# A change to a kernel

A Trainium2 kernel in raw Bass. Each change is traced through the code before it is run; then its result is given, and at the end why.

## The inputs

From the reference program:

~~~python
D_MODEL = 1024
BATCH = 1
SEQ = 256
DEPTH = 2
CHUNK = 64
HEAD_DIM = 64
H_A = 8
LEFT_CHUNKS = 8
REL_MAX = 256
H_B = 4
H_C = 8
H_IDX = 4
D_IDX = 64
TOPK_MAX = 256
H_X = 4
MEM_LEN = 256
D_FF = -(-8 * D_MODEL // (3 * 256)) * 256
QB = 128
ROPE_THETA = 10000.0
EPS = 1e-6
W_A = H_A * HEAD_DIM
W_B = H_B * 2 * HEAD_DIM
W_C = H_C * HEAD_DIM
IN_SPLITS = (W_A, W_A, W_A, W_B, W_B, W_B, W_C, W_C, W_C, H_IDX * D_IDX, D_IDX, H_IDX, 3 * D_MODEL)
N_IN = 3 * W_A + 3 * W_B + 3 * W_C + H_IDX * D_IDX + D_IDX + H_IDX + 3 * D_MODEL
REL_TABLE = CHUNK + REL_MAX
GRID_W = 64
CTX_LEN = 256
N_MOD = 9
RMS_EPS = 1e-6
GN_EPS = 1e-6
D_FF_2 = 2816
NA_HEADS = 8
NA_HEAD_DIM = 64
NA_WIDTH = NA_HEADS * NA_HEAD_DIM
WIN_R = 8
WIN_C = 16
HY_WIDTH = D_MODEL - NA_WIDTH
HY_BANDS = 8
HY_EMB = 1 + 2 * HY_BANDS
HY_ORDER = 64
HY_TARGET = 1e-2
HY_FAST_PCT = 0.3
HY_SLOW_PCT = 1.5
EVEN_IN = 3 * NA_WIDTH + 3 * HY_WIDTH
EVEN_CAT = NA_WIDTH + HY_WIDTH
RET_HEADS = 4
RET_CHUNK = 128
def setup_inputs(seed=0):
    out = dict(first_inputs(seed))
    for name, value in second_inputs(seed + 1).items():
        if name != "x":
            out[name + "_2"] = value
    return out
def setup_inputs(seed=0):
    import zlib
    import numpy as np
    out = dict(_drawn_inputs(seed))
    spreads = {}
    factors = {'norm_cross': 5.578,
     'mem_norm': 3.863,
     'na_q_gain_2': 8.0,
     'na_k_gain_2': 8.0,
     'na_rpb_2': 37.042,
     'hy_conv_b_2': 8.0,
     'hy_fb1_2': 7.221,
     'hy_fb2_2': 8.0,
     'hy_fb3_2': 5.084,
     'hy_freq_2': 8.0}
    for name, (base, spread) in spreads.items():
        noise = np.random.default_rng([zlib.crc32(name.encode()), seed]).standard_normal(out[name].shape)
        drawn = base * np.exp(spread * noise) if base else spread * noise
        out[name] = jnp.asarray(drawn.astype(out[name].dtype))
    for name, factor in factors.items():
        out[name] = (out[name] * factor).astype(out[name].dtype)
    return out
~~~

## The kernel

This version passes the check below. Parts that the changes do not touch are left out, as marked.

~~~python
import math
from contextlib import ExitStack
import numpy as np
import concourse.bass as bass
from concourse import mybir
F32 = mybir.dt.float32
F32R = mybir.dt.float32r
ALU = mybir.AluOpType
ACT = mybir.ActivationFunctionType
AX_X = mybir.AxisListType.X
P = 128
NT = 256
# ... lines 13 to 18 left out
OFF_QI, OFF_KI, OFF_WI, OFF_G = 4608, 4864, 4928, 4932
def column_layout():
    at, n = {}, 0
# ... lines 22 to 27 left out
        at[name] = n
# ... lines 29 to 44 left out
    pick = np.zeros((128, 12), f32)
# ... lines 46 to 51 left out
    pick = np.arange(128) % 32
# ... lines 53 to 55 left out
    pick = np.arange(128) % 64
    parts = []
# ... lines 58 to 83 left out
SEMS = ("pe", "dve", "act", "pool")
LOADS = ("x", "cols", "base", "rope", "mem", "rel0", "rel1", "lam0", "lam1", "ctx", "namask", "rpb", "dft", "win",
         "emb", "fw1", "fw2", "fw3", "fw4", "axial", "decay", "out")
PROJ, ROT, STAT, MODB = (0, 1, 2, 3), (4, 5), 5, 7
BESIDE = ((3, 4), (5,), (6,))
ONE, TWO = (((3,), (4,)), (5,), (6,)), (((3, 1), (4, 2)), (5, 0), (6,))
# ... lines 90 to 96 stand in the diff
BIAS = 14472
OTP = {"a": (17544, 18568), "b": (19592, 20616), "c": (21640, 22664)}
OB32 = 4096
# ... lines 100 to 110 stand in the diff
class Counts:
    def __init__(self):
        self.at = {}
        self.final = False
        self.bank = {}
        self.before = {}
# ... lines 117 to 126 left out
        for i, (_, _, nk, _, _) in enumerate(self.blocks):
# ... lines 128 to 134 left out
        self.bank[fill] = b
        self.before[fill] = self.held.get(b)
# ... lines 137 to 150 left out
        self.AR, self.name, self.h, self.l, self.n, self.T = AR, name, hi, lo, n, T
        self.waited, self.norm = set(), None
    def hi(self, c, a=0, b=None):
        return self.AR[:, self.h + c * self.T + a:self.h + c * self.T + (self.T if b is None else b)]
    def lo(self, c, a=0, b=None):
# ... lines 156 to 159 left out
    def __init__(self, name, off, n, size, step=None):
        self.name, self.off, self.n, self.size, self.step = name, off, n, size, size if step is None else step
        self.k = 0
    def get(self):
        k = self.k
        self.k += 1
        return k, self.off + (k % self.n) * self.step
    def freed(self, k):
        return ("free", self.name, k)
    def earlier(self, k):
        return ("free", self.name, k - self.n) if k >= self.n else None
def k_groups(k0, k1, n=4):
    return [(k, min(n, k1 - k)) for k in range(k0, k1, n)]
def run(*gens):
# ... lines 174 to 179 stand in the diff
class Engine:
    name = None
    def __init__(self, K, io, mem, banks, sems, e):
        self.K, self.io, self.mem, self.banks, self.sems, self.e = K, io, mem, banks, sems, e
        self.A, self.AR, self.X, self.small = mem["A"], mem["AR"], mem["X"], mem["small"]
# ... lines 185 to 190 left out
        self.mod_step, self.fences, self.paces, self.second = 0, 0, 0, 0
        self.filler = self.modulations()
        self.known = None
    def mark(self, *events, on=None, by=1):
        on = on or self.name
        n = self.K.n.get(on, 0) + by
        self.K.n[on] = n
        for v in events:
            if self.K.final and self.K.at.get(v) != (on, n):
                raise ValueError(f"{v} is not where the walk before had it")
            self.K.at[v] = (on, n)
        return self.sems[on], by
    def after(self, event):
        if self.K.final and event not in self.K.at:
            raise ValueError(f"nothing signals {event}")
        on, n = self.K.at.get(event, ("pe", 1))
        return self.sems[on], n
    def own(self):
        return self.sems[self.name], self.K.n.get(self.name, 0)
    def bank(self, fill):
        return self.banks[self.K.bank.get(fill, 0)]
# ... lines 212 to 218 left out
    def pair(self, name, hi, lo, n, T):
# ... lines 220 to 235 stand in the diff
            f()
    def pipeline(self, units, filler=None, per=0.0, newest_first=False, side=None):
        live, units, owed = [], list(units), 0.0
        while units or live:
            new = [units.pop(0)] if units else []
# ... lines 241 to 256 stand in the diff
            next(self.filler, None)
# ... lines 258 to 282 left out
    def project_t(self, name, src, n0, ncols, x, evacuate=None, c0=0, c1=None, a=0, b=None, group=PROJ, row0=0, wide=512, hurry=False):
        c1 = x.n if c1 is None else c1
        for b0, n, k0, nk, _ in self.take_blocks(src, n0, ncols, x.n, c0, c1, row0, wide):
            last = b0 + n == ncols and k0 + nk == c1
# ... lines 287 to 295 stand in the diff
                yield
    def project_n(self, name, src, n0, ncols, x, toks, evacuate=None, group=PROJ):
        for b0, n, k0, nk, _ in self.take_blocks(src, n0, ncols, x.n, 0, x.n, 0, 512):
# ... lines 299 to 304 stand in the diff
                yield
# ... lines 306 to 362 left out
    def layer_one(self, l, h, memory, keep_memory):
        h = self.mixing(l, h, memory, keep_memory)
        qx, hi, lo = 4096, 5120, 5632
# ... lines 366 to 368 left out
        ox.parts = lambda c: []
        rings = self.pair_rings(("x", l), PAIR_C, 3, 2, 256)
        units = []
# ... lines 372 to 383 left out
        hid = self.pair(("hid", l), 4096, 9728, 22, NT)
        run(self.swiglu_in(("gu", l), self.io["w_gu"][l], h, hid, 0, 22, 15360, 8))
        nn, ready = self.norm(("mix", l), NORM1, NT), None
        if l == 1:
            self.fence(("act",))
# ... lines 389 to 395 stand in the diff
            h = self.H1("h mix 1")
            self.next_norm(nn, self.xl, h, gain=self.cl("norm_mix", 8, 8))
# ... lines 398 to 407 left out
        N = self.norm(which, 17544 + s * 1536, NT)
# ... lines 409 to 411 left out
        N = self.half_norm("context")
# ... lines 413 to 419 left out
    def swiglu_in(self, name, w, x, hid, f0, f1, tmp, n_tmp, half=2816):
        bufs = self.ring((name, "th"), tmp, n_tmp, x.T)
# ... lines 422 to 425 left out
            def gate(m, f):
                kept[m] = k, o = bufs.get()
                self.silu(f, self.A[:, o:o + x.T], bufs, k, x.T)
            def up(m, f, b0=b0):
                k, o = kept[m]
                c = b0 // P + m - f0
                self.gated(f, self.A[:, o:o + x.T], bufs, k, hid, c, x.T)
                if late:
                    late.pop()()
                late.append(lambda: self.gated_low(self.A[:, o:o + x.T], bufs, k, hid, c))
# ... lines 436 to 438 left out
    def mixing(self, l, h, memory, keep_memory):
        A, AR, w_in = self.A, self.AR, self.io["w_in"][l]
# ... lines 441 to 450 left out
        proj = {}
        for br in "abc":
            f = plain if br == "a" else rotary
            o = OFF_Q[br]
            how = {"group": PROJ} if br == "a" else {"group": FEW, "wide": 256}
            proj[br] = chain([] if br == "a" else self.project_t(("q" + br, l), w_in, o, 512, h, f(QKV[br][0], 0.125), **how),
                             self.project_t(("k" + br, l), w_in, o + 512, 512, h, f(QKV[br][1]), **how),
# ... lines 458 to 464 stand in the diff
        self.catch_up()
        if keep_memory is not None:
            keep_memory()
        self.fence()
        self.fence(("act",))
# ... lines 470 to 476 stand in the diff
                for t in range(2):
                    nk = P * (t + 1)
                    s_ = r * NT + t * P
                    if br == "a":
                        bo = 0 if t == 0 else 128
                        add, ready = A[:, BIAS + r * 768:BIAS + (r + 1) * 768].rearrange("p (h k) -> p h k", h=2)[:, :, bo:bo + nk], ("bias", l)
                    else:
                        add, ready = self.mask(t).unsqueeze(1).broadcast_to((P, 2, nk)), ("mask", l, t)
# ... lines 485 to 523 stand in the diff
        self.next_norm(nc_, self.xl, h, gain=self.cl("norm_cross", 8 * l, 8))
# ... lines 525 to 534 left out
    def even(self, i, h, N):
        A, AR, w = self.A, self.AR, self.io["even_in_2"][0]
# ... lines 537 to 541 left out
        QA, KA, VA, X0, X1, VV = 8192, 10240, 12288, 14336, 16384, 18432
        BI = 20480
        run(self.project_t("q na", w, 0, 512, h, lambda m, f: self.normed(f, A[:, QA + m * 512:QA + (m + 1) * 512], self.stat("q gain", 1), sqb, rsb)))
        run(self.project_t("k na", w, 512, 512, h, lambda m, f: self.normed(f, A[:, KA + m * 512:KA + (m + 1) * 512], self.cl("k_gain"), sqb, rsb)))
        run(self.project_n("v na", w, 1024, 512, h, 4, lambda nb, m, f: self.keep(f, A[:, VA + m * 512:VA + (m + 1) * 512], m % 2)))
# ... lines 547 to 553 stand in the diff
            for t in range(4):
                k0, nk = (0, 512) if t < 2 else (256, 256)
                s_ = r * 512 + t * P
                units.append(self.attention(
                    ("na", r, t), A[:, QA + s_:QA + s_ + P], A[:, KA + r * 512 + k0:KA + r * 512 + 512], nk,
# ... lines 559 to 572 stand in the diff
        cat2 = self.pair("cat2", X0, X1, 4, 512)
        ctb = self.ring("ct", 6144, 2, NT)
        both = self.pair("both", 0, 0, 8, 512)
        both.hi = lambda c, a=0, b=None: AR[:, QA + c * 512:QA + (c + 1) * 512] if c < 4 else cat2.hi(c - 4)
# ... lines 577 to 590 stand in the diff
    def filter_chain(self):
        for _ in range(11):
# ... lines 593 to 610 left out
    def odd(self, i, h, N):
        A, AR, w = self.A, self.AR, self.io["ret_in_2"][0]
        QR, KR, VR, SG = 8192, 10240, 14336, 22528
# ... lines 614 to 619 left out
        gb = self.ring("gate r", SG + 4096, 2, 256)
# ... lines 621 to 625 left out
        rings = self.ring("at", 5632, 8, 256), self.ring("ob", 0, 2, 512), self.ring("yb", 7680, 2, 512, step=SG + 4096 - 7680)
# ... lines 627 to 631 left out
        out.parts = lambda c: [("ret", c // 4)]
# ... lines 633 to 636 left out
    def second_block(self):
        self.second = 1
        self.await_context()
        N = self.norm("second", NORM2, 512)
        for i in range(2):
# ... lines 642 to 655 left out
            T = 512 if i == 0 else NT
            h = self.pair(("h b", i), 0, 4096, 8, T)
            self.next_norm(N, self.x3[:, :, 0:T], h, mod=(i, 2))
            N = self.norm("third", NORM2, 512) if i == 0 else None
            self.ffn(i, 8, io["ffn_b_in_2"][i], io["ffn_b_out_2"][i], h, N)
    def modulation(self, i, j):
        while self.groups_done() < 3 * i + j + 1:
            next(self.filler)
        self.fence(("dve",), ("act",))
        self.gains(i, j)
    def norm(self, name, off, T):
        A = self.A
# ... lines 668 to 670 left out
    def add_x(self, scale, N):
        return lambda m, f: (self.add_x_out(f, m, scale), N is not None and self.norm_feed(N, m, self.xl[:, m, :], ("x", f)))
# ... lines 673 to 684 stand in the diff
        kp, op = pb.get()
# ... lines 686 to 693 left out
        kt, ot = ptb.get()
# ... lines 695 to 703 stand in the diff
        q, k, v = QKV["b"]
        nk, name, A = P * (t + 1), ("b", l, hd, t), self.A
        self.diff_scores(name, [A[c * 64:c * 64 + 64, q + hd * NT + t * P:q + hd * NT + (t + 1) * P] for c in range(2)],
                         [A[c * 64:c * 64 + 64, k + hd * NT:k + hd * NT + nk] for c in range(2)], nk)
        yield
        st = self.stat(("diff", name), 7)
        (k0, o0), (k1, o1) = pb.get(), pb.get()
        p0, p1 = A[:, o0:o0 + nk], A[:, o1:o1 + nk]
        self.diff_exp(name, p0, p1, nk, st, pb, k0, k1)
        yield
        self.diff_scale(name, p0, p1, st, pb, k1)
        yield
        kt, ot = ptb.get()
        pt = A[:, ot:ot + nk]
        self.diff_turn(name, p0, pt, nk, pb, k0, ptb, kt)
        yield
        o = OB32 + hd * NT + t * P
        self.diff_values(name, pt, nk, [A[:, v + m * 512 + hd * P:v + m * 512 + (hd + 1) * P] for m in range(t + 1)], A[:, o:o + P], ptb, kt)
    def selection(self, l):
        A = self.A
# ... lines 724 to 740 left out
        for k0, nk in k_groups(0, 8):
# ... lines 742 to 769 left out
    def norm_apply(self, N, x, pair, gain=None, mod=None, out=None, then=None):
# ... lines 771 to 783 left out
class TensorE(Engine):
# ... lines 785 to 800 left out
        nk, n = block[2], block[4]
        s = self.mem["split"][i % SPLIT]
        hi, lo = (s[:, o:o + nk * n].rearrange("p (c n) -> p c n", c=nk) for o in (0, 2048))
# ... lines 804 to 813 left out
    def project_t(self, name, src, n0, ncols, x, evacuate=None, c0=0, c1=None, a=0, b=None, group=PROJ, row0=0, wide=512, hurry=False):
        e = self.e
        c1 = x.n if c1 is None else c1
        T = (x.T if b is None else b) - a
        at = None
        for b0, n, k0, nk, block in self.take_blocks(src, n0, ncols, x.n, c0, c1, row0, wide):
# ... lines 820 to 825 left out
            if fresh:
                for c in range(nk):
                    if c in ready:
                        e.wait_ge(*self.after(ready[c]))
                    e.wait_ge(*self.after(("norm hi", x.norm, c)))
                    for m in range(n // P):
                        if c == 0 and self.K.before[fills[m]] is not None:
                            e.wait_ge(*self.after(("free", self.K.before[fills[m]])))
                        out, m_ = self.banks[waits[m]][:, 0:T], slice(m * P, (m + 1) * P)
# ... lines 835 to 837 left out
                    for m in range(n // P):
# ... lines 839 to 844 stand in the diff
            for m in range(n // P):
                m_ = slice(m * P, (m + 1) * P)
                out = self.banks[waits[m]][:, 0:T]
                for c in range(nk):
                    first, last = k0 + c == c0, k0 + c == c1 - 1
                    if m == 0 and c in ready:
                        e.wait_ge(*self.after(ready[c]))
                    self.await_chunk(x, k0 + c)
                    if first and self.K.before[fills[m]] is not None:
                        e.wait_ge(*self.after(("free", self.K.before[fills[m]])))
# ... lines 855 to 861 stand in the diff
                    mm.then_inc(*self.mark(*done))
                self.catch_up()
# ... lines 864 to 866 left out
    def project_n(self, name, src, n0, ncols, x, toks, evacuate=None, group=PROJ):
        e = self.e
        at = None
        for b0, n, k0, nk, block in self.take_blocks(src, n0, ncols, x.n, 0, x.n, 0, 512):
# ... lines 871 to 875 left out
            for m in range(toks):
                out, s_ = self.banks[waits[m]][:, 0:n], (m * P, (m + 1) * P)
                for c in range(nk):
                    first, last = k0 + c == 0, k0 + c == x.n - 1
                    if m == 0 and c in ready:
                        e.wait_ge(*self.after(ready[c]))
                    self.await_chunk(x, k0 + c)
                    if first and self.K.before[fills[m]] is not None:
                        e.wait_ge(*self.after(("free", self.K.before[fills[m]])))
# ... lines 885 to 890 stand in the diff
                self.catch_up()
# ... lines 892 to 898 left out
        for k0, nk in k_groups(0, 8):
# ... lines 900 to 947 left out
        for N in parts:
# ... lines 949 to 974 left out
    def att_turn(self, name, p, d, pt, nk, pb, kp, db, kd, ptb, kt, where):
# ... lines 976 to 982 left out
        self.e.wait_ge(*self.after(("diagonal", name)))
        for h in range(2):
            for k in range(n):
                mm = self.e.matmul(outs[h][:, k * P:(k + 1) * P], p[:, h * nk + k * P:h * nk + (k + 1) * P], d[:, h * P:(h + 1) * P], start=True, stop=True)
# ... lines 987 to 993 stand in the diff
        for k in range(n):
            for h in range(2):
                mm = self.e.matmul(out[64 * h:64 * h + 64, 0:P], vs[k][:, 64 * h:64 * h + 64], pt[:, h * nk + k * P:h * nk + (k + 1) * P], start=k == 0, stop=k == n - 1)
        mm.then_inc(*self.mark(("full", f), ptb.freed(kt)))
    def diff_turn(self, name, p, pt, nk, pb, kp, ptb, kt):
# ... lines 999 to 1003 left out
        mm.then_inc(*self.mark(("full", f), pb.freed(kp)))
# ... lines 1005 to 1017 left out
    def subln(self, l, pair):
        for half in range(2):
            f = ("subln", l, half)
            out = self.fresh(f, (ROT[half],))
            self.e.wait_ge(*self.after(("subln square", l)))
            self.e.matmul(out[:, :], self.ones[:, :], self.A[:, 5120 + 512 * half:5632 + 512 * half], start=True, stop=True).then_inc(*self.mark(("full", f)))
# ... lines 1024 to 1058 left out
        e, A, f = self.e, self.A, ("filter", n)
# ... lines 1060 to 1069 left out
        e, A = self.e, self.A
# ... lines 1071 to 1092 left out
        A = self.A
# ... lines 1094 to 1112 left out
        e, A, KR, QR = self.e, self.A, 10240, 8192
        for kt in range(4):
# ... lines 1115 to 1137 left out
class ScalarE(Engine):
# ... lines 1139 to 1164 left out
    def load_filter(self):
        A, io = self.A, self.io
# ... lines 1167 to 1171 left out
        self.load("fw4", A[0:64, FW4:FW4 + 1024], io["hy_fw4_2"][0])
# ... lines 1173 to 1178 stand in the diff
    def load_decay(self):
# ... lines 1180 to 1185 left out
        i, c0, hi, lo = self.split_views(q)
# ... lines 1187 to 1203 left out
    def norm_apply(self, N, x, pair, gain=None, mod=None, out=None, then=None):
# ... lines 1205 to 1231 left out
    def gate(self, f, th, gb, k):
        e = self.e
        e.wait_ge(*self.after(("full", f)))
        if gb.earlier(k):
            e.wait_ge(*self.after(gb.earlier(k)))
        e.activation(th, self.bank(f)[:, 0:NT], ACT.Tanh, scale=0.5).then_inc(*self.mark(("free", f), ("tanh", gb.name, k)))
    def up(self, f, br, th, y, gb, k, py, c):
        if br == 2:
            self.e.wait_ge(*self.after(("y sum", py.name, c)))
            self.e.activation(py.hi(c), y, ACT.Copy).then_inc(*self.mark(("y hi", py.name, c)))
# ... lines 1242 to 1256 left out
    def att_exp(self, name, p, nk, add, ready, st, pb, kp):
        e = self.e
        e.wait_ge(*self.after(("max", name)))
        if pb.earlier(kp):
            e.wait_ge(*self.after(pb.earlier(kp)))
# ... lines 1262 to 1265 left out
    def att_turn(self, name, p, d, pt, nk, pb, kp, db, kd, ptb, kt, where):
# ... lines 1267 to 1269 left out
        for h, f in enumerate(fills):
            e.wait_ge(*self.after(("full", f)))
# ... lines 1272 to 1281 stand in the diff
        if ptb.earlier(kt):
            e.wait_ge(*self.after(ptb.earlier(kt)))
        e.activation(pt, self.bank(f)[:, 0:nk], ACT.Copy).then_inc(*self.mark(("free", f), ("pt", name)))
    def diff_exp(self, name, p0, p1, nk, st, pb, k0, k1):
        e, b = self.e, self.bank(("s", name))
        e.wait_ge(*self.after(("max", name)))
        for c, (p, k) in enumerate(((p0, k0), (p1, k1))):
            if pb.earlier(k):
                e.wait_ge(*self.after(pb.earlier(k)))
            e.activation(p, b[:, c * nk:(c + 1) * nk], ACT.Exp, bias=st[:, c:c + 1], accum_out=st[:, 2 + c:3 + c]).then_inc(
                *self.mark(*([("free", ("s", name)), ("exp", name)] if c else [])))
    def diff_scale(self, name, p0, p1, st, pb, k1):
        self.e.wait_ge(*self.after(("sum", name)))
        self.e.activation(p0, p0, ACT.Copy, scale=st[:, 4:5]).then_inc(*self.mark(("p first", name)))
    def diff_values(self, name, pt, nk, vs, o, ptb, kt):
        f = ("o", name)
        self.e.wait_ge(*self.after(("full", f)))
        self.e.activation(o, self.bank(f)[:, 0:P], ACT.Copy).then_inc(*self.mark(("free", f)))
    def lam(self, l):
        g = self.mem["lgs"]
# ... lines 1302 to 1307 stand in the diff
        for half in range(2):
            f, a, b = ("subln", l, half), 512 * half, 512 * half + 512
            e.wait_ge(*self.after(("full", f)))
            e.activation(self.A[:, 6144 + a:6144 + b], self.bank(f)[:, :], ACT.Sqrt, bias=self.epsc[:, 0:1], scale=8.0).then_inc(*self.mark(("free", f), ("subln root", l, half)))
            e.wait_ge(*self.after(("subln", l, half)))
            e.activation(AR[:, pair.h + a:pair.h + b], self.A[:, OB32 + a:OB32 + b], ACT.Copy).then_inc(*self.mark(("subln hi", l, half)))
# ... lines 1314 to 1411 left out
class VectorE(Engine):
# ... lines 1413 to 1423 left out
    def low(self, out, v, hi):
        return self.e.tensor_tensor(out, v, hi.bitcast(F32), ALU.subtract)
# ... lines 1426 to 1429 left out
        i, c0, hi, lo = self.split_views(q)
# ... lines 1431 to 1441 left out
    def norm_apply(self, N, x, pair, gain=None, mod=None, out=None, then=None):
# ... lines 1443 to 1495 left out
        self.e.tensor_tensor(th, self.bank(f)[:, 0:T], th, ALU.mult).then_inc(*self.mark(("free", f), ("gated", bufs.name, k)))
# ... lines 1497 to 1499 left out
    def up(self, f, br, th, y, gb, k, py, c):
        e = self.e
        e.wait_ge(*self.after(("full", f)))
        e.wait_ge(*self.after(("tanh", gb.name, k)))
        if br == 0:
            self.stt(y, th, 1.0, self.bank(f)[:, 0:NT], ALU.add, ALU.mult).then_inc(*self.mark(("free", f), gb.freed(k)))
            return
        self.stt(th, th, 1.0, self.bank(f)[:, 0:NT], ALU.add, ALU.mult).then_inc(*self.mark(("free", f)))
        e.wait_ge(*self.own())
        e.tensor_tensor(y, y, th, ALU.add).then_inc(*self.mark(gb.freed(k), *([("y sum", py.name, c)] if br == 2 else [])))
        if br == 2:
            e.wait_ge(*self.after(("y hi", py.name, c)))
            self.low(py.lo(c), y, py.hi(c)).then_inc(*self.mark((py.name, c)))
# ... lines 1513 to 1520 left out
            e.tensor_tensor(self.A[:, o:o + NT], self.bank(f)[:, 0:NT], self.A[:, ROPE + NT:ROPE + 2 * NT], ALU.mult).then_inc(*self.mark(("free", f), ("sine", f)))
# ... lines 1522 to 1530 left out
        self.e.tensor_copy(self.A[:, WI:WI + 8], self.bank(f)[:, 0:8]).then_inc(*self.mark(("free", f), ("head weights", l)))
# ... lines 1532 to 1537 left out
        e.tensor_scalar(sc if hd == 0 else tmp, b, 0.0, w, ALU.max, ALU.mult).then_inc(*self.mark(("free", f)))
# ... lines 1539 to 1562 left out
    def att_scale(self, name, d, st, db, kd):
# ... lines 1564 to 1566 left out
        if db.earlier(kd):
            e.wait_ge(*self.after(db.earlier(kd)))
# ... lines 1569 to 1578 stand in the diff
        e.wait_ge(*self.after(("full", f)))
# ... lines 1580 to 1605 left out
        self.e.tensor_scalar(self.stat(("subln", l), 1), self.cl("subln", l), 0.2 + 0.6 * math.exp(-0.3 * l), None, ALU.mult).then_inc(*self.mark(("subln gain", l)))
    def subln(self, l, pair):
        e, A = self.e, self.A
        for half in range(2):
            a, b = 512 * half, 512 * half + 512
            v, r = A[:, OB32 + a:OB32 + b], A[:, 6144 + a:6144 + b]
            e.wait_ge(*self.after(("subln root", l, half)))
            e.reciprocal(r, r).then_inc(*self.mark(("subln scale", l, half)))
            e.wait_ge(*self.own())
            self.stt(v, v, self.stat(("subln", l), 1), r, ALU.mult, ALU.mult).then_inc(*self.mark(("subln", l, half)))
            e.wait_ge(*self.after(("subln hi", l, half)))
            self.low(self.AR[:, pair.l + a:pair.l + b], v, self.AR[:, pair.h + a:pair.h + b]).then_inc(*self.mark((pair.name, 2 * half), (pair.name, 2 * half + 1)))
# ... lines 1618 to 1631 left out
            self.e.tensor_tensor(out[:, :, :, s], b[:, :, :, s], bias, ALU.add).then_inc(*self.mark(*([("free", f)] if s else [])))
# ... lines 1633 to 1666 left out
        e, A, f = self.e, self.A, ("filter", n)
# ... lines 1668 to 1671 left out
        e.tensor_scalar(arg, self.bank(f)[0:64, 0:256], fb, fr, ALU.add, ALU.mult).then_inc(*self.mark(("free", f)))
# ... lines 1673 to 1684 left out
        e, A = self.e, self.A
# ... lines 1686 to 1694 left out
                e.tensor_tensor(dst, self.bank(f)[:, :], win, ALU.mult).then_inc(*self.mark(("free", f)))
# ... lines 1696 to 1704 left out
        e, A = self.e, self.A
# ... lines 1706 to 1719 left out
        e, A, X0, X1 = self.e, self.A, 14336, 16384
# ... lines 1721 to 1743 left out
            e.tensor_tensor(tmp, self.bank(f)[:, 0:NT], self.A[:, at:at + NT], ALU.mult).then_inc(*self.mark(("free", f)))
            e.wait_ge(*self.own())
            e.wait_ge(*self.after(("cosine", f)))
            e.tensor_tensor(dst, dst, tmp, ALU.add).then_inc(*self.mark(("rotated", f), tmpb.freed(k)))
# ... lines 1748 to 1755 left out
        lg, v, lo = g[:, 0:8], [g[:, 8 * k + 8:8 * k + 16] for k in range(6)], self.cl("logit", 0, 8)
# ... lines 1757 to 1788 left out
        for kt in range(4):
# ... lines 1790 to 1794 left out
            e.tensor_tensor(at, self.bank(f)[:, 0:NT], self.A[:, m:m + 256], ALU.mult).then_inc(*self.mark(("free", f), ("at", hd, kt)))
# ... lines 1796 to 1810 left out
        self.e.tensor_tensor(sg, sg, self.bank(f)[:, :].rearrange("p (m t) -> p m t", m=4), ALU.mult).then_inc(*self.mark(("free", f)))
# ... lines 1812 to 1819 left out
class GpSimdE(Engine):
# ... lines 1821 to 1829 left out
    def norm_feed(self, N, m, v, ready):
        e, name = self.e, N["name"]
        if 1 <= m < 4:
# ... lines 1833 to 1838 stand in the diff
        e.wait_ge(*self.after(f"rel{l}"))
# ... lines 1840 to 1851 left out
            e.tensor_tensor(dst, dst, self.A[:, ot:ot + NT], ALU.add).then_inc(*self.mark(("rotated", f), tmpb.freed(j)))
# ... lines 1853 to 1867 left out
        e, A = self.e, self.A
# ... lines 1869 to 1921 left out
        src, k0, nk, n0, n = self.K.blocks[i]
# ... lines 1923 to 1947 left out
def build(nc, io):
    with ExitStack() as es:
# ... lines 1950 to 1957 left out
        with nc.sbuf_tensor("A", [P, ARENA], F32) as A:
            mem["A"] = A
        mem["AR"] = sb("AR", ARENA, dt=F32R)
        ps = mem["ps"] = es.enter_context(nc.psum_tensor("ps", [P, 4096], F32))
        banks = [ps[:, i * 512:(i + 1) * 512] for i in range(8)]
        sems = {n: es.enter_context(nc.semaphore("s_" + n)) for n in SEMS + LOADS + tuple(f"w{i}" for i in range(RAW)) + tuple(f"m{i}" for i in range(MODS))}
        K = Counts()
        order = (TensorE, VectorE, ScalarE, GpSimdE, SyncE)
        K.restart()
        for engine in order:
            walk(engine(K, io, mem, banks, sems, Still()))
        K.restart()
        K.final = True
        block = es.enter_context(nc.Block())
        @block.tensor
        def _(e):
            walk(TensorE(K, io, mem, banks, sems, e))
# ... lines 1975 to 2027 left out
def kernel(**inputs):
# ... lines 2029 to 2032 left out
    io = {n: nc.dram_tensor(n, a.shape, F32, kind="ExternalInput").ap() for n, a in arrays.items()}
    io["outT"] = nc.dram_tensor("outT", [128, 8, 256], F32, kind="ExternalOutput").ap()
# ... lines 2035 to 2038 left out
~~~

## The check

Each version is built for the chip and then run in the instruction-level simulator with its race detector on. The run must end, and the outputs must be finite and agree with the reference within bounds. A version can fail by a data race, a semaphore race, a deadlock, NaN or inf, wrong values, a read of memory that it has not written, or a refusal by the build. The simulator fills memory that was never written with NaN and refuses most reads of bytes that still belong to an earlier tile. The race detector takes semaphore waits and drains, with what follows from them, as order. Queue order serves between TensorE's matmuls and transposes, except in the row-tile case below; on another engine it does not order a compute instruction's write after an earlier compute instruction's read, whatever the distance. It also counts as data races, when nothing orders them, two engines on one PSUM bank and 32-partition quadrant, reads included; two matmuls from different row tiles of one tiling mode into one bank and quadrant; and two Pool instructions in which different Q7 cores both read or both write the same 16 partitions, the cores being counted from each operand's start partition. A wait on an engine's compute instruction covers its earlier compute instructions. Most reads of SBUF or PSUM bytes last written under another tensor's name are refused, padding included.

## Change 1, to the kernel above

~~~diff
--- before.py
+++ after.py
@@ -90,7 +90,7 @@
 FEW = (0, 1, 2)
 WIDE = (0, 1, 2, 3, 4)
 ALL = tuple(range(7))
-STRIP, PACE = 266, (9, 4)
+STRIP, PACE = 266, (8, 4)
 QKV = {"a": (4096, 5120, 6144), "b": (7168, 8192, 9216), "c": (10240, 11264, 12288)}
 QI, KI, WI, MASK = 13312, 13824, 14080, 14088
 SC, IT = 10240, 10624
@@ -100,11 +100,11 @@
 LAM = 19592
 PB, PT = 23688, 24968
 TRIO = (((3,), (4,)), (5, 2), (6,))
-PAIR_A, PAIR_C = (20000, 22048, 22560), (14472, 16008, 16520)
+PAIR_A, PAIR_C = (20000, 21536, 22048, 23072), (14472, 16008, 16520, 26248)
 ROPE, RAWQ, TMPQ = 25736, 26248, 26760
 NORM1, NORM2 = 23688, 23552
-HYENA = (4, 5, 6)
-FW, ARG, SIN, FW4, DFT, FIL, HS = 10240, 10752, 20992, 15360, 10240, 12288, 24576
+HYENA = (3, 4, 5)
+FW, ARG, SIN, FW4, DFT, FIL, HS = 10240, 10752, 11264, 15360, 10240, 12288, 24576
 WIN, WB = 22016, 24064
 ZS, TP = (12288, 4096), 0
 YS = tuple(20992 + 1024 * k for k in range(4)), tuple(2048 + 512 * k for k in range(4))
@@ -174,6 +174,10 @@
     for g in gens:
         for _ in g:
             pass
+def coarse(gen, n):
+    for k, _ in enumerate(gen):
+        if k % n == n - 1:
+            yield
 def chain(*gens):
     for g in gens:
         yield from g
@@ -220,16 +224,20 @@
         return Pair(self.AR, name, hi, lo, n, T)
     def ring(self, name, off, n, size, step=None):
         return Ring(name, off, n, size, step)
-    def fence(self, who=SEMS, of=SEMS):
+    def note(self, of=SEMS):
         f = self.fences
         self.fences += 1
         if self.name in of:
             self.K.at["fence", f, self.name] = (self.name, self.K.n.get(self.name, 0))
+        return f
+    def meet(self, f, who=SEMS, of=SEMS):
         for o in of:
             if self.name in who and not (o == "pe" and self.name == "pe"):
                 sem, n = self.after(("fence", f, o))
                 if n > 0:
                     self.e.wait_ge(sem, n)
+    def fence(self, who=SEMS, of=SEMS):
+        self.meet(self.note(of), who, of)
     def catch_up(self):
         todo, self.late = self.late, []
         for f in todo:
@@ -241,16 +249,20 @@
             if newest_first:
                 for u in new:
                     next(u)
-            live = [u for u in live if next(u, StopIteration) is not StopIteration] + new
+            parts, still = max(1, len(live)), []
+            for k in range(parts) if newest_first else range(parts - 1, -1, -1):
+                if k < len(live) and next(live[k], StopIteration) is not StopIteration:
+                    still.insert(len(still) if newest_first else 0, live[k])
+                owed += per / parts
+                while filler is not None and owed >= 1:
+                    next(filler, None)
+                    owed -= 1
+            live = still + new
             if not newest_first:
                 for u in new:
                     next(u)
             if side is not None:
                 next(side, None)
-            owed += per
-            while filler is not None and owed >= 1:
-                next(filler, None)
-                owed -= 1
         self.catch_up()
     def fill(self, n):
         for _ in range(n):
@@ -287,9 +299,8 @@
             self.paced()
             self.prepare(1 if hurry and last else AHEAD)
             for m in range(n // P):
-                for c in range(nk):
-                    if c % 4 == 3 and c < nk - 1:
-                        yield
+                for c in range(nk - 1):
+                    yield
                 self.catch_up()
                 if k0 + nk == c1:
                     evacuate(b0 // P + m, (name, b0 // P + m))
@@ -299,6 +310,8 @@
             self.paced()
             self.prepare(AHEAD)
             for m in range(toks):
+                for c in range(nk - 1):
+                    yield
                 self.catch_up()
                 if k0 + nk == x.n:
                     evacuate(b0 // 512, m, (name, b0 // 512, m))
@@ -389,7 +402,7 @@
             self.load_context()
             ready = self.context_norm()
             self.modulation(0, 0)
-        for _ in self.project_t(("down", l), self.io["w_down"][l], 0, 1024, hid, self.add_x(0.5, nn), group=WIDE, hurry=True):
+        for _ in coarse(self.project_t(("down", l), self.io["w_down"][l], 0, 1024, hid, self.add_x(0.5, nn), group=WIDE, hurry=True), 4):
             if ready is not None:
                 next(ready, None)
         if l == 0:
@@ -458,7 +471,7 @@
                              self.project_n(("v" + br, l), w_in, o + 1024, 512, h, 2, values(QKV[br][2]), group=how["group"]))
         run(first_a, self.indexer(l, h, w_in, memory, (rotary(QI), rotary(QI), rotary(KI, at=2), lambda m, f: self.index_weights(f, l))))
         pick = self.selection(l)
-        for _ in proj["a"]:
+        for _ in coarse(proj["a"], 4):
             if memory is not None:
                 next(memory, None)
             next(pick, None)
@@ -470,7 +483,7 @@
         self.load_lambda(l)
         pb, ptb = self.ring(("pb", l), PB, 5, 256), self.ring(("pt", l), PT, 3, 256)
         def branch_units(br):
-            rings = self.pair_rings((br, l), *((PAIR_A, 4) if br == "a" else (PAIR_C, 3)), 2, 256)
+            rings = self.pair_rings((br, l), PAIR_A if br == "a" else PAIR_C, 3, 2, 256)
             q, k, v = QKV[br]
             hi, lo = OTP[br]
             for r in range(4):
@@ -485,39 +498,49 @@
                     yield self.attention(
                         (br, l, r, t), A[:, q + s_:q + s_ + P], A[:, k + r * NT:k + r * NT + nk], nk,
                         [A[:, v + m * 512 + r * P:v + m * 512 + (r + 1) * P] for m in range(t + 1)], hi + s_, lo + s_, rings,
-                        add=add, ready=ready, where=ONE if br == "a" else TWO)
-        self.pipeline(branch_units("a"), proj["b"], 20 / 13, side=pick)
+                        add=add, ready=ready, where=ONE)
+        self.pipeline(branch_units("a"), proj["b"], 80 / 13, side=pick)
         run(proj["b"])
         run(pick)
         self.fence()
         self.lam(l)
-        self.pipeline([self.diff_unit(l, hd, t, pb, ptb) for hd in range(4) for t in range(2)], proj["c"], 20 / 12)
+        self.pipeline([self.diff_unit(l, hd, t, pb, ptb) for hd in range(4) for t in range(2)], proj["c"], 80 / 12)
         run(proj["c"])
-        self.fence()
-        self.pipeline(branch_units("c"), self.filler, 0.25)
-        self.fence()
+        self.catch_up()
+        rotated = self.note()
         po = {br: self.pair(("o" + br, l), *OTP[br], 4, NT) for br in "abc"}
         po["a"].parts = po["c"].parts = lambda c: []
         self.stat(("subln", l), 1)
         self.subln_start(l)
         Y, TG = 7168, 9216
         py = self.pair(("y", l), 11264, 13312, 8, NT)
-        gb = self.ring(("gate", l), TG, 8, NT)
+        gb, gc = self.ring(("gate", l), TG, 4, NT), self.ring(("gate c", l), 23688, 8, NT)
+        kept = {}
+        def gates(br, nb, bufs, **how):
+            def gate(m, f):
+                kept[br, nb, m] = k, o = bufs.get()
+                self.gate(f, A[:, o:o + NT], bufs, k)
+            return self.project_t(("g" + br, l, nb), w_in, OFF_G + "abc".index(br) * 1024 + nb * 512, 512, h, gate, **how)
+        def ups(br, nb, bufs, **how):
+            def up(m, f):
+                k, o = kept[br, nb, m]
+                c = nb * 4 + m
+                self.up(f, "abc".index(br), A[:, o:o + NT], A[:, Y + c * NT:Y + (c + 1) * NT], bufs, k, py, c)
+            return self.project_t(("up" + br, l, nb), self.io["w_up_" + br][l], nb * 512, 512, po[br], up, **how)
+        few = {"group": FEW, "wide": 256}
+        run(gates("a", 0, gb, **few))
+        self.subln(l, po["b"])
+        self.meet(rotated)
+        beside = chain(ups("a", 0, gb, **few), gates("b", 0, gb, **few), ups("b", 0, gb, **few),
+                       gates("a", 1, gb, **few), ups("a", 1, gb, **few), gates("b", 1, gb, **few), ups("b", 1, gb, **few))
+        self.pipeline(branch_units("c"), beside, 8)
+        chosen = self.note()
+        run(beside)
         for nb in range(2):
-            for br, name in enumerate("acb"):
-                ref = "abc".index(name)
-                kept = {}
-                def gate(m, f):
-                    kept[m] = k, o = gb.get()
-                    self.gate(f, A[:, o:o + NT], gb, k)
-                def up(m, f, br=br, nb=nb):
-                    k, o = kept[m]
-                    c = nb * 4 + m
-                    self.up(f, br, A[:, o:o + NT], A[:, Y + c * NT:Y + (c + 1) * NT], gb, k, py, c)
-                run(self.project_t(("g" + name, l, nb), w_in, OFF_G + ref * 1024 + nb * 512, 512, h, gate, group=WIDE))
-                if nb == 0 and br == 0:
-                    self.subln(l, po["b"])
-                run(self.project_t(("up" + name, l, nb), self.io["w_up_" + name][l], nb * 512, 512, po[name], up, group=WIDE))
+            run(gates("c", nb, gc, group=WIDE))
+            if nb == 0:
+                self.meet(chosen)
+            run(ups("c", nb, gc, group=WIDE))
         nc_ = self.norm(("cross", l), NORM1, NT)
         run(self.project_t(("out", l), self.io["w_out"][l], 0, 1024, py, self.add_x(0.5, nc_), group=WIDE, hurry=True))
         h = self.H1(("h cross", l))
@@ -547,7 +570,7 @@
         self.fence()
         def hyena(k, off):
             return self.project_t(("hy", k), w, 1536 + 512 * k, 512, h, lambda m, f: self.conv(f, A[:, off + m * 512:off + (m + 1) * 512], 4 * k + m), group=(0, 1), wide=256)
-        rings = self.pair_rings("na", (24576, 26624, 14336), 2, 1, 512)
+        rings = self.pair_rings("na", (24576, 26624, 14336, 20992), 2, 1, 512)
         units = []
         for r in range(4):
             bi = A[:, BI + r * 1024:BI + (r + 1) * 1024].rearrange("p (h k) -> p h k", h=2)
@@ -559,14 +582,14 @@
                     [A[:, VA + m * 512 + r * P:VA + m * 512 + (r + 1) * P] for m in range(0 if t < 2 else 2, 4)], QA + s_, BI + r * 1024 + t * P, rings,
                     add=bi[:, :, t * 256:(t + 1) * 256] if t < 2 else None, ready="window" if t < 2 else None, where=TRIO))
         beside, side = chain(hyena(2, VV), hyena(1, X1)), self.filter_chain()
-        self.pipeline(units, beside, 16 / 20, side=side)
+        self.pipeline(units, beside, 64 / 20, side=side)
         run(beside, side)
         self.filter_end()
         self.fence(("pool",), ("dve",))
         self.hyena_z()
         self.load_dft()
         late = self.hyena_spectra()
-        for _ in hyena(0, X0):
+        for _ in coarse(hyena(0, X0), 4):
             next(late, None)
         run(late)
         self.fence(("pool",), ("dve",))
@@ -577,14 +600,14 @@
         both.lo = lambda c, a=0, b=None: AR[:, BI + c * 1024:BI + c * 1024 + 512] if c < 4 else cat2.lo(c - 4)
         both.parts = lambda c: [] if c < 4 else [("cat2", c - 4, 0), ("cat2", c - 4, 1)]
         self.modulation(i, 2)
-        out = self.project_t("even out", self.io["even_out_2"][0], 0, 1024, both, self.add_mod(i, 5, 512, N), group=(0, 1, 2, 3, 4, 5), hurry=True)
+        out = self.project_t("even out", self.io["even_out_2"][0], 0, 1024, both, self.add_mod(i, 5, 512, N), group=(0, 1, 2, 6, 3, 4), hurry=True)
         self.products(0)
         for n in range(2):
             self.spectra(1, n)
         self.fill(1)
         self.products(1)
         self.inverse(0, cat2, ctb)
-        for _ in range(4):
+        for _ in range(16):
             next(out)
         self.inverse(1, cat2, ctb)
         run(out)
@@ -673,12 +696,12 @@
     def add_mod(self, i, k, T, N, half=None):
         return lambda m, f: (self.add_mod_out(f, m, i, k, T, half), N is not None and self.norm_feed(N, m, self.x3[:, m, 0:T], ("x", f)))
     def pair_rings(self, name, at, n, m, size):
-        return self.ring(("p", name), at[0], n, 2 * size), self.ring(("diagonal", name), at[1], 2, 2 * P), self.ring(("pt", name), at[2], m, 2 * size)
+        return self.ring(("p", name), at[0], n, 2 * size), self.ring(("diagonal", name), at[1], 2, 2 * P), self.ring(("pt", name), at[2], m, 2 * size), self.ring(("o", name), at[3], 3, P)
     def scores_of(self, name, n):
         b = self.K.bank.get(("s", name, 0), 0)
         return self.mem["ps"][:, 512 * b:512 * b + 1024].rearrange("p (h k) -> p h k", h=2)[:, :, 0:n]
     def attention(self, name, q, k, nk, vs, hi, lo, rings, add=None, ready=None, where=TWO):
-        pb, db, ptb = rings
+        pb, db, ptb, ob = rings
         A, AR = self.A, self.AR
         self.att_scores(name, q, k, nk, where)
         yield
@@ -695,9 +718,11 @@
         pt = A[:, ot:ot + 2 * nk]
         self.att_turn(name, p, d, pt, nk, pb, kp, db, kd, ptb, kt, where)
         yield
-        self.att_values(name, pt, nk, vs, AR[:, hi:hi + P], ptb, kt, where)
+        ko, oo = ob.get()
+        o = A[:, oo:oo + P]
+        self.att_values(name, pt, nk, vs, o, ptb, kt, ob, ko, where)
         yield
-        self.att_low(name, AR[:, hi:hi + P], AR[:, lo:lo + P])
+        self.att_low(name, o, AR[:, hi:hi + P], AR[:, lo:lo + P], ob, ko)
     def halves_turned(self, name, nk):
         return [("t", name)] if nk <= 256 else [("t", name, 0), ("t", name, 1)]
     def diff_unit(self, l, hd, t, pb, ptb):
@@ -839,6 +864,8 @@
                         mm = e.matmul(self.banks[waits[m]][:, 0:T], wh[:, c, m * P:(m + 1) * P], x.lo(c, a, b), start=False, stop=False)
                 mm.then_inc(*self.mark(("used", i)))
                 for m in range(n // P):
+                    for c in range(nk - 1):
+                        yield
                     self.catch_up()
                     yield
                 continue
@@ -855,7 +882,7 @@
                     e.matmul(out, wh[:, c, m_], x.hi(k0 + c, a, b), start=first, stop=False)
                     e.matmul(out, wh[:, c, m_], x.lo(k0 + c, a, b), start=False, stop=False)
                     mm = e.matmul(out, wl[:, c, m_], x.hi(k0 + c, a, b), start=False, stop=last)
-                    if c % 4 == 3 and c < nk - 1:
+                    if c < nk - 1:
                         yield
                 done = [("full", fills[m])] * (k0 + nk == c1) + [("used", i)] * (m == n // P - 1)
                 if done:
@@ -885,6 +912,8 @@
                     e.matmul(out, x.hi(k0 + c, *s_), wh[:, c, :], start=first, stop=False)
                     e.matmul(out, x.hi(k0 + c, *s_), wl[:, c, :], start=False, stop=False)
                     mm = e.matmul(out, x.lo(k0 + c, *s_), wh[:, c, :], start=False, stop=last)
+                    if c < nk - 1:
+                        yield
                 done = [("full", fills[m])] * (k0 + nk == x.n) + [("used", i)] * (m == toks - 1)
                 if done:
                     mm.then_inc(*self.mark(*done))
@@ -987,7 +1016,7 @@
             if h < len(fills) - 1:
                 mm.then_inc(*self.mark(("full", fills[h])))
         mm.then_inc(*self.mark(("full", fills[-1]), pb.freed(kp), db.freed(kd)))
-    def att_values(self, name, pt, nk, vs, hi, ptb, kt, where):
+    def att_values(self, name, pt, nk, vs, o, ptb, kt, ob, ko, where):
         f, n = ("o", name), nk // P
         out = self.fresh(f, where[2])
         self.e.wait_ge(*self.after(("pt", name)))
@@ -1173,6 +1202,7 @@
         self.load("win", self.a3(WIN - 512, 2, 1024)[:, :, 512:1024], io["k_win"].rearrange("p (m x) -> p m x", m=2))
     def load_dft(self):
         self.e.wait_ge(*self.own())
+        self.e.wait_ge(*self.after(("full", ("taps", "backward", 1))))
         self.load("dft", self.A[:, DFT:DFT + 2048], self.io["k_dft"])
     def load_axial(self):
         self.load("axial", self.A[:, 22528:23552], self.io["k_axial"])
@@ -1272,10 +1302,12 @@
             if h == 0 and ptb.earlier(kt):
                 e.wait_ge(*self.after(ptb.earlier(kt)))
             e.activation(pt[:, h * w:(h + 1) * w], self.bank(f)[:, 0:w], ACT.Copy).then_inc(*self.mark(("free", f), *([("pt", name)] if f == fills[-1] else [])))
-    def att_values(self, name, pt, nk, vs, hi, ptb, kt, where):
+    def att_values(self, name, pt, nk, vs, o, ptb, kt, ob, ko, where):
         f = ("o", name)
         self.e.wait_ge(*self.after(("full", f)))
-        self.e.activation(hi, self.bank(f)[:, 0:P], ACT.Copy).then_inc(*self.mark(("o hi", name)))
+        if ob.earlier(ko):
+            self.e.wait_ge(*self.after(ob.earlier(ko)))
+        self.e.activation(o, self.bank(f)[:, 0:P], ACT.Copy).then_inc(*self.mark(("free", f)))
     def diff_turn(self, name, p, pt, nk, pb, kp, ptb, kt):
         e, f = self.e, ("t", name)
         e.wait_ge(*self.after(("full", f)))
@@ -1302,6 +1334,7 @@
         self.e.wait_ge(*self.after(("lambda sums", l)))
         self.e.activation(g[:, 34:36], g[:, 32:34], ACT.Exp).then_inc(*self.mark(("lambda exp", l)))
     def subln_start(self, l):
+        self.e.wait_ge(*self.own())
         self.e.activation(self.A[:, 5120:6144], self.A[:, OB32:OB32 + 1024], ACT.Square).then_inc(*self.mark(("subln square", l)))
     def subln(self, l, pair):
         e, AR = self.e, self.AR
@@ -1569,10 +1602,6 @@
         e.wait_ge(*self.own())
         for h in range(2):
             e.tensor_scalar(d[:, h * P:(h + 1) * P], self.base[:, 0:P], st[:, 4 + h:5 + h], None, ALU.mult).then_inc(*self.mark(*([("diagonal", name)] if h else [])))
-    def att_low(self, name, hi, lo):
-        f = ("o", name)
-        self.e.wait_ge(*self.after(("o hi", name)))
-        self.low(lo, self.bank(f)[:, 0:P], hi).then_inc(*self.mark(("free", f)))
     def diff_exp(self, name, p0, p1, nk, st, pb, k0, k1):
         e, f = self.e, ("s", name)
         s2 = self.bank(f)[:, 0:2 * nk].rearrange("p (c k) -> p c k", c=2)
@@ -1833,6 +1862,12 @@
             e.wait_ge(*self.after(("norm square", name, m)))
             e.wait_ge(*self.own())
             e.tensor_tensor(N["acc"], N["acc"], N["sq"][m % 2], ALU.add).then_inc(*self.mark(("norm sum", name, m)))
+    def att_low(self, name, o, hi, lo, ob, ko):
+        e = self.e
+        e.wait_ge(*self.after(("free", ("o", name))))
+        e.tensor_copy(hi, o).then_inc(*self.mark())
+        e.wait_ge(*self.own())
+        e.tensor_tensor(lo, o, hi.bitcast(F32), ALU.subtract).then_inc(*self.mark(ob.freed(ko)))
     def load_bias(self, l):
         e = self.e
         keys = self.A[:, BIAS:BIAS + 3072].rearrange("p (h k) -> p h k", h=8)
~~~

### Trace

1. Hunks in order.
- `PACE` 9→8: modulation pacing.
- `PAIR_A`, `PAIR_C` gain an o-ring offset; `HYENA` becomes banks 3, 4, 5; `SIN` moves 20992→11264.
- `coarse` groups steps.
- `fence` splits into `note` and `meet`.
- `pipeline` steps live units newest first and spreads filler between them.
- `project_t`, `project_n` yield per chunk, in the base walk and on TensorE; callers are rescaled.
- Branch a's p ring goes from 4 slots to 3, branch c moves to `ONE`, and the gate/up order becomes a, b beside branch c, then c.
- The na rings gain o at 20992; the even-out banks become 0, 1, 2, 6, 3, 4.
- `att_values` writes fp32 `o` and frees the bank; `att_low` moves from VectorE to Pool.
- `load_dft` and `subln_start` gain waits.

2. Ring extents. Branch a: p 20000 + 3·512 = 21536; diagonal to 22048; pt to 23072; o to 23456, below `PB` 23688. Branch c: p 14472–16008, diagonal to 16520, pt to 17544, which is `OTP["a"]`'s start; o 26248–26632, inside the old `RAWQ` (26248–26760). Do rotations of branch c still use `RAWQ`? `rotated = self.note()` follows `run(proj["c"])` and `catch_up()`, and every compute engine executes `self.meet(rotated)` before `branch_units("c")`. Closed.

3. Yield counts. At wide 512 the callers' figures fit nk = 4: 3 + 1 = 4 steps per m in each block of four chunks, so `coarse(..., 4)` keeps one of these. At wide 256, nk = 8 gives 8 steps where there were 2. 20/13→80/13 and 16/20→64/20 follow. TensorE's fresh branch yields nk−1 and then 1 per m, its normal branch the same, the base walk the same. `next(out)` 16 times is four steps in each of four fills. The engines stay aligned.

4. Work before `meet(rotated)`. `gates("a", 0)` lets ScalarE write `gb` at 9216–10240, which is V of branch b. Might `diff_values` still be reading it? ScalarE's `gate` waits `("full", f)`, a TensorE increment later than every diff matmul, and MATMULs complete in program order by the Trainium skill's TensorE page. Closed. `subln_start` reads 4096–5120, which ScalarE wrote in `diff_values`; the added `wait_ge(*self.own())` orders that. It writes 5120–6144, old K of a, behind the fence after branch a. `subln` writes 6144–7168 and 19592–21640, also behind that fence. It covers the LAM area, whose reads come before `lambda exp`, earlier on ScalarE.

5. Beside branch c. Branch c reads 10240–13312 and the mask, and writes 14472–17544, 21640–23688 and the o ring. The side work writes Y 7168–9216 and `gb` 9216–10240, and reads h, po a 17544–19592 and po b 19592–21640. All are disjoint. Y covers Q and K of b: `meet(rotated)` includes pe. Banks: FEW 0, 1, 2 against ONE 3, 4, 5, 6; old `TWO` used 0, 1 and 2 and is gone here. `gb` has 4 slots: gates a take k = 0..3, ups a free them, gates b take 4..7 and wait `earlier(k)`, and so on to the last ups b. Every wait points to earlier program text.

6. Accumulation into Y. `up` uses a = 0, b = 1, c = 2. br 0 writes y, br 1 adds, br 2 adds and signals `y sum`. For c = 0..3 and 4..7 each sees a, b, c in that order, with `own()` before the add. `py` hi 11264–13312 overlaps K and V of c; lo 13312–15360 overlaps the mask and p ring. Both are written only in `ups("c")`, after `meet(chosen)`, taken after the pipeline. `gates("c")` precedes that meet but writes 23688–25736, old PB and PT, released by `rotated`. TensorE reads po c after waiting for Pool's noted count. `NORM1` is at 23688 too: its feed follows "out" fills, which need all py chunks and so the last reads of `gc`. Closed.

7. Pool `att_low`. Operands are SBUF: `o` fp32, hi and lo in AR; no PSUM, which Pool cannot touch. It waits `("free", ("o", name))`, ScalarE's copy into `o`. The copy increments and `own()` waits before hi is read, and `ob.freed(ko)` comes on the last read of o. ScalarE waits `ob.earlier(ko)`: unit 3 on unit 0. The VectorE method is removed, so no engine expects `o hi`.

8. Does newest-first stepping deadlock? The factors 20/13 and 8 units suggest six stages: scores, exp, scale, turn, values, low (the deciding lines are partly left out). In na, p has 2 slots: exp(u) in trip u+1 needs TensorE's turn(u−2) of the same trip, now later in the text. ScalarE pauses there. TensorE's turn(u−2) needs diagonal(u−2) and turn bank 5 or 2, released in an earlier trip. Between them lie at most two filler steps (0.64 per part); a bank of group (0, 1) is reused eight or more steps after its evacuation in the ordinary branch. No cycle is seen. The pt ring has one slot: ScalarE turn(u) waits TensorE values(u−1), which needs pt(u−1) and bank 6, both from earlier trips. Branches a and c have 3 p slots and need only turn(u−3), from the trip before.

9. na o ring 20992–21376 lies in the bias of r = 0, h = 1 (20992–21504). Unit 0 writes 20992–21120, unit 1 21120–21248, both in t = 0's bias; unit 2 writes 21248–21376, t = 1's bias, read by unit 1. Each write waits `full` of its values, behind scale and hence behind the adds. Later units carry biases at 21504 and above. Closed.

10. `SIN` at 11264 is K of r = 2, read by units 8–11. `filter_chain` begins with `for _ in range(11)`; its body is left out. If each turn yields, real work starts on the twelfth call, trip 11, after scores of unit 11 were emitted. K of r = 3 starts at 11776; ARG's spacing 10752–11264 suggests 512 columns, and the same size ends at 11776. The sine writes hang on filter fills issued after those scores.

11. `SIN` now sits under DFT 10240–12288. `load_dft` adds a wait for `("full", ("taps", "backward", 1))`, so TensorE's sine reads finish before the DMA. The signalling line is left out; a missing name would raise in the final walk.

12. `HYENA` now holds both score banks 3 and 4. A filter fill in bank 4 between scores(u) and exp(u) would cycle, because exp(u) needs a later turn(u−2). Old `HYENA` held bank 4 with the same two p slots, so such a fill would have cycled before as well; which group the filter takes is not printed. In the even-out overlap the first four fills hold 0, 1, 2, 6, apart from 3, 4, 5.

13. TensorE's read of `both` c < 4 has empty parts while Pool now writes those bytes. Spectra inputs come through `hyena_z`, placed after a fence that makes Pool wait. A wait on Pool's z there would cover the earlier `att_low`; its lines are left out.

14. Weighing: no printed line shows a fault. The riskiest new access is `SIN` over K of r = 2 and under DFT, closed by `for _ in range(11)` and the new wait in `load_dft`. Next is Pool's output read by even out, resting on unseen waits. The forecast is a pass, with a race there as the main remaining risk.

Verdict before the run: it passes the check (chance of passing: 73 in 100).

### Result

The version passed the check. It also gave the right result on a Trainium2 chip.

## Why change 1 passed

A near version failed with a data race:

~~~text
PsumBankConflict: PSUM bank conflict (core 0): PE WRITE(ps) and the earlier DVE READ(ps) both use PSUM bank 6, partitions 0-31, and nothing orders them: the earlier instruction is DVE instruction #154 and engine PE is only synchronized with DVE instructions through #149.
Prior Instruction I-20496 : DVE TensorTensor wait:S[s_act]>=104 out=[dt.float32r@AR_set+18568:[[27136, 128], [1, 128]]] in=[dt.float32@ps_set+3072:[[4096, 128], [1, 128]], dt.float32@AR_set+17544:[[27136, 128], [1, 128]]] op=AluOpType.subtract  update:S[s_dve]++1
[cut]
~~~

From that version to this one (the hunks that bear on the fault; 8 others are left out):

~~~diff
--- before.py
+++ after.py
@@ -87,9 +87,9 @@
 PROJ, ROT, STAT, MODB = (0, 1, 2, 3), (4, 5), 5, 7
 BESIDE = ((3, 4), (5,), (6,))
-ONE, TWO = (((3,), (4,)), (5,), (8, 9, 10, 11)), (((3, 1), (4, 2)), (5, 0), (8, 9, 10, 11))
+ONE, TWO = (((3,), (4,)), (5,), (6,)), (((3, 1), (4, 2)), (5, 0), (6,))
 FEW = (0, 1, 2)
 WIDE = (0, 1, 2, 3, 4)
 ALL = tuple(range(7))
-STRIP, PACE = 266, (9, 4)
+STRIP, PACE = 266, (8, 4)
 QKV = {"a": (4096, 5120, 6144), "b": (7168, 8192, 9216), "c": (10240, 11264, 12288)}
 QI, KI, WI, MASK = 13312, 13824, 14080, 14088
@@ -100,10 +100,10 @@
 LAM = 19592
 PB, PT = 23688, 24968
-TRIO = (((3,), (4,)), (5, 2), (8, 9, 10, 11))
-PAIR_A, PAIR_C = (20000, 22048, 22560), (14472, 16008, 16520)
+TRIO = (((3,), (4,)), (5, 2), (6,))
+PAIR_A, PAIR_C = (20000, 21536, 22048, 23072), (14472, 16008, 16520, 26248)
 ROPE, RAWQ, TMPQ = 25736, 26248, 26760
 NORM1, NORM2 = 23688, 23552
 HYENA = (3, 4, 5)
-FW, ARG, SIN, FW4, DFT, FIL, HS = 10240, 10752, 20992, 15360, 10240, 12288, 24576
+FW, ARG, SIN, FW4, DFT, FIL, HS = 10240, 10752, 11264, 15360, 10240, 12288, 24576
 WIN, WB = 22016, 24064
 ZS, TP = (12288, 4096), 0
@@ -720,7 +719,9 @@
         self.att_turn(name, p, d, pt, nk, pb, kp, db, kd, ptb, kt, where)
         yield
-        self.att_values(name, pt, nk, vs, AR[:, hi:hi + P], ptb, kt, where)
+        ko, oo = ob.get()
+        o = A[:, oo:oo + P]
+        self.att_values(name, pt, nk, vs, o, ptb, kt, ob, ko, where)
         yield
-        self.att_low(name, AR[:, hi:hi + P], AR[:, lo:lo + P])
+        self.att_low(name, o, AR[:, hi:hi + P], AR[:, lo:lo + P], ob, ko)
     def halves_turned(self, name, nk):
         return [("t", name)] if nk <= 256 else [("t", name, 0), ("t", name, 1)]
@@ -1301,8 +1303,10 @@
                 e.wait_ge(*self.after(ptb.earlier(kt)))
             e.activation(pt[:, h * w:(h + 1) * w], self.bank(f)[:, 0:w], ACT.Copy).then_inc(*self.mark(("free", f), *([("pt", name)] if f == fills[-1] else [])))
-    def att_values(self, name, pt, nk, vs, hi, ptb, kt, where):
+    def att_values(self, name, pt, nk, vs, o, ptb, kt, ob, ko, where):
         f = ("o", name)
         self.e.wait_ge(*self.after(("full", f)))
-        self.e.activation(hi, self.bank(f)[:, 0:P], ACT.Copy).then_inc(*self.mark(("o hi", name)))
+        if ob.earlier(ko):
+            self.e.wait_ge(*self.after(ob.earlier(ko)))
+        self.e.activation(o, self.bank(f)[:, 0:P], ACT.Copy).then_inc(*self.mark(("free", f)))
     def diff_turn(self, name, p, pt, nk, pb, kp, ptb, kt):
         e, f = self.e, ("t", name)
@@ -1599,8 +1603,4 @@
         for h in range(2):
             e.tensor_scalar(d[:, h * P:(h + 1) * P], self.base[:, 0:P], st[:, 4 + h:5 + h], None, ALU.mult).then_inc(*self.mark(*([("diagonal", name)] if h else [])))
-    def att_low(self, name, hi, lo):
-        f = ("o", name)
-        self.e.wait_ge(*self.after(("o hi", name)))
-        self.low(lo, self.bank(f)[:, 0:P], hi).then_inc(*self.mark(("free", f)))
     def diff_exp(self, name, p0, p1, nk, st, pb, k0, k1):
         e, f = self.e, ("s", name)
@@ -1863,4 +1863,10 @@
             e.wait_ge(*self.own())
             e.tensor_tensor(N["acc"], N["acc"], N["sq"][m % 2], ALU.add).then_inc(*self.mark(("norm sum", name, m)))
+    def att_low(self, name, o, hi, lo, ob, ko):
+        e = self.e
+        e.wait_ge(*self.after(("free", ("o", name))))
+        e.tensor_copy(hi, o).then_inc(*self.mark())
+        e.wait_ge(*self.own())
+        e.tensor_tensor(lo, o, hi.bitcast(F32), ALU.subtract).then_inc(*self.mark(ob.freed(ko)))
     def load_bias(self, l):
         e = self.e
@@ -1989,5 +1995,5 @@
         mem["AR"] = sb("AR", ARENA, dt=F32R)
         ps = mem["ps"] = es.enter_context(nc.psum_tensor("ps", [P, 4096], F32))
-        banks = [ps[:, i * 512:(i + 1) * 512] for i in range(8)] + [ps[:, 3072 + i * P:3200 + i * P] for i in range(4)]
+        banks = [ps[:, i * 512:(i + 1) * 512] for i in range(8)]
         sems = {n: es.enter_context(nc.semaphore("s_" + n)) for n in SEMS + LOADS + tuple(f"w{i}" for i in range(RAW)) + tuple(f"m{i}" for i in range(MODS))}
         K = Counts()
~~~

The decisive place is the attention output's PSUM bank. Here `where[2]` is `(6,)` and `banks` has eight whole banks. Each fill of bank 6 therefore follows the earlier holder's `("free", ...)`, a wait whose handling in `fresh` is not printed. ScalarE marks that event on `e.activation(o, self.bank(f)[:, 0:P], ACT.Copy)`, the only read of the bank in `att_values`. Pool's `att_low` then works from the SBUF copy `o`.

The near version split bank 6 into four entries, `(8, 9, 10, 11)` over `ps[:, 3072 + i * P:3200 + i * P]`. The free events then kept apart bytes but not banks. TensorE could fill another quarter while VectorE's `att_low` still read one. The message shows this: DVE #154 reads `ps_set+3072` and writes `AR_set+18568`, the first unit of branch a, while PE is ordered only through #149. The PE write is not named; it is likely the next unit's values going into quarter 9.

The deciding rule is per bank and 32-partition quadrant. The message, the check and the Trainium skill's PSUM page all state it, the page with reads included and measured on trn2. The kernel before the change also kept one whole bank, freed by VectorE's last read.

The trace in hindsight. The forecast was right. Step 7 decided it: the copy frees the bank, Pool touches SBUF only, and the `o` ring is handed back on its last read. Step 5 kept 0, 1, 2 apart from 3, 4, 5, 6. The trace did not ask whether each `("free", f)` covers the whole of bank 6; it ranked `SIN` as riskiest instead. Steps 8, 10, 11, 12 and 13 rested partly on left-out lines: the stages, the filter body, the signal behind `load_dft`, the filter's banks and Pool's z wait. The pass settles these for the simulator; the given chip run had right results, which alone proves no ordering. The near version's chip behaviour is not run.

To carry over. When a change moves or subdivides a PSUM output that one engine fills and another evacuates, check that each refill waits for the last reader of the whole bank and quadrant, not just of its own columns.
